# A change to a kernel

A Trainium2 kernel in raw Bass. Each change is traced through the code before it is run; then its result is given, and at the end why.

## The inputs

From the reference program:

~~~python
D_MODEL = 1024
BATCH = 1
SEQ = 512
DEPTH = 1
GRID_W = 64
CTX_LEN = 256
MIX_WIDTH = D_MODEL
HG_WIDTH = MIX_WIDTH // 2
HG_HEADS = 4
HG_KDIM = 128
HG_KEYS = HG_HEADS * HG_KDIM
HG_VDIM = HG_WIDTH // HG_HEADS
SC_WIDTH = MIX_WIDTH - HG_WIDTH
CONV_W = 3
CHUNK = 32
N_EXPERTS = 16
EC_CAPACITY = 2
EXPERT_DFF = 2 * D_MODEL
N_MOD = 6
EPS = 1e-6
IN_COLS = 3 * HG_KEYS + 2 * HG_WIDTH + 3 * SC_WIDTH
D_MIX = D_MODEL
HEAD_DIM = 64
RWKV_HEADS = 6
D_RWKV = RWKV_HEADS * HEAD_DIM
DECAY_LORA = 64
AAA_LORA = 64
GATE_LORA = 128
RWKV_LNX_EPS = 64e-5
MOBA_HEADS = 6
D_MOBA = MOBA_HEADS * HEAD_DIM
MOBA_BLOCK = 256
MOBA_TOPK = 3
MOBA_QCHUNK = 32
GMLP_GROUPS = 4
D_GMLP = GMLP_GROUPS * HEAD_DIM
GMLP_CHUNK = 128
D_FF = ((8 * D_MODEL // 3 + 255) // 256) * 256
NORM_EPS = 1e-6
A_COLS = 3 * D_RWKV + DECAY_LORA + AAA_LORA + GATE_LORA
B_COLS = 3 * D_MOBA
C_COLS = 2 * D_GMLP
D_IN = A_COLS + B_COLS + C_COLS
_first_inputs = second_inputs
_narrow_inputs = second_inputs
def setup_inputs(seed=0):
    out = dict(first_inputs(seed))
    for name, value in second_inputs(seed + 1).items():
        if name != "x":
            out[name + "_2"] = value
    for name, value in third_inputs(seed + 2).items():
        if name != "x":
            out[name + "_3"] = value
    return out
def setup_inputs(seed=0):
    import zlib
    import numpy as np
    out = dict(_drawn_inputs(seed))
    spreads = {}
    factors = {}
    for name, (base, spread) in spreads.items():
        noise = np.random.default_rng([zlib.crc32(name.encode()), seed]).standard_normal(out[name].shape)
        drawn = base * np.exp(spread * noise) if base else spread * noise
        out[name] = jnp.asarray(drawn.astype(out[name].dtype))
    for name, factor in factors.items():
        out[name] = (out[name] * factor).astype(out[name].dtype)
    return out
~~~

## The kernel

This version passes the check below. Parts that the changes do not touch are left out, as marked.

~~~python
from contextlib import ExitStack
import numpy as np
import concourse.bass as bass
from concourse import mybir
F32 = mybir.dt.float32
U32 = mybir.dt.uint32
I32 = mybir.dt.int32
ALU = mybir.AluOpType
ACT = mybir.ActivationFunctionType
AX = mybir.AxisListType
P = 128
D = 1024
# ... lines 13 to 70 left out
EXP_START = CHUNK0["experts"]
EXP_END = EXP_START + EXPERTS * EXP_CHUNKS
EXP_RING = 6
LENT0 = CHUNK0["wout2"] - 1
LENT1 = CHUNK0["wout2"] + 1
def slot_use(g):
    held = lambda slot: EXP_START // RING + (slot < EXP_START % RING)
    if g < EXP_START:
        return g % RING, g // RING + 1
    if g < EXP_END:
        n = g - EXP_START
        if n in LENT_ONCE:
            return LENT_ONCE[n], 1
        m = {4: 3, 6: 4, 7: 5}.get(n, n if n < 3 else n - len(LENT_ONCE))
        if m % EXP_RING < RING:
            return RING + m % EXP_RING, m // EXP_RING + 1
        slot = (EXP_START + m % EXP_RING) % RING
        return slot, held(slot) + m // EXP_RING + 1
    m = g - EXP_END
    slot = (EXP_START + 1 + m) % RING
    last = (EXPERTS * EXP_CHUNKS - len(LENT_ONCE)) // EXP_RING
    return slot, held(slot) + last + (slot == EXP_START % RING) + m // RING + 1
LENT_ONCE = {3: 6, 5: 7}
SCATTERED = (41, 42, 43, 50, 51, 52, 14, 15)
def deep_blocks(k_tiles):
    return [(k, min(4, (k_tiles - k) // 2)) for k in range(0, k_tiles, 8)]
def deep_places(k_tiles):
    places, chunk, at = {}, 0, 0
    for p in range(4):
        for b, (_, n) in enumerate(deep_blocks(k_tiles)):
            if at + 4 * n > WT:
                chunk, at = chunk + 1, 0
            places[p, b] = chunk, at
            at += 4 * n
    return places
VECTORS = [
    ("c2", 16), ("b_ada", 48), ("norm_mix", 8), ("norm_ffn", 8), ("norm_final", 8), ("lb", 16),
    ("hg_norm", 1), ("conv1", 12), ("w_router", 128),
    ("pre_mix", 8), ("mu", 11), ("w0", 3), ("a0", 3), ("k_k", 3), ("k_a", 3), ("r_k", 3),
    ("lnx_g", 3), ("lnx_b", 3), ("ln_g", 2), ("ln_b", 2), ("post_mix", 8), ("pre_ffn", 8),
    ("post_ffn", 8), ("w2a2", 384), ("g2", 384), ("ws", 512), ("bs", 256),
    ("mix_pre3", 8), ("q_norm", 3), ("kv_norm", 2), ("conv3", 248), ("conv_b", 8), ("ln3_g", 8),
    ("ln3_b", 8), ("b_pw2", 8), ("mix_post3", 8), ("mlp_pre3", 8), ("mlp_post3", 8),
]
CONSTANTS = [
    ("ident", 128), ("ones", 128), ("ones64", 128), ("lt", 128), ("le", 128), ("future", 128),
    ("swap", 128), ("eps", 4), ("invf", 1), ("sgn", 1),
    ("blk_le", 128), ("blk_ge", 128), ("iota", 512), ("reset", 512), ("tok", 4), ("own16", 16),
    ("vblk", 4), ("onerow", 512), ("mean", 128),
]
def offsets(parts):
    at, out = 0, {}
    for name, n in parts:
        out[name] = (at, n)
        at += n
    return out, at
VOFF, NV = offsets(VECTORS)
COFF, NC = offsets(CONSTANTS)
SILU_DONE, LORA_IN, ROTARY = 1, 2, 3
CONTEXT_KEYS, LOW_RANK = 1, 2
KEY_SUMS, Y_SUMS, CONV_SUM = 0, 3, 6
LEVELS_IN, POSITIONS_IN = 16, 32
class Semaphores:
    def __init__(self, nc, stack):
        self.nc, self.stack, self.known, self.seen = nc, stack, {}, {}
    def __getitem__(self, name):
        if name not in self.known:
            self.known[name] = self.stack.enter_context(self.nc.semaphore(name))
        return self.known[name]
    def next(self, reader, name, step=1):
        self.seen[reader, name] = self.seen.get((reader, name), 0) + step
        return self.seen[reader, name]
def three_blocks(nc, x_in, ctx_in, vec_in, const_in, levels_in, pos_in, w_in, out):
    with ExitStack() as stack:
        S = Semaphores(nc, stack)
        sb = lambda name, shape, dt=F32: stack.enter_context(nc.sbuf_tensor(name, shape, dt))
        ring = sb("ring", [P, RING, WT, P])
        X = sb("X", [P, KD, T])
        H = sb("H", [P, KD, T])
        A = sb("A", [P, ARENA, T])
        vec = sb("vec", [P, NV])
        con = sb("con", [P, NC])
        small = sb("small", [P, 512])
        PS = stack.enter_context(nc.psum_tensor("PS", [P, 8, T], F32))
        def vcol(name, j, n=1):
            return vec[:, VOFF[name][0] + j:VOFF[name][0] + j + n]
        def ccol(name, j=0, n=1):
            return con[:, COFF[name][0] + j:COFF[name][0] + j + n]
        ident, ones, ones64 = ccol("ident", 0, P), ccol("ones", 0, P), ccol("ones64", 0, P)
        eps = ccol("eps", 0)
        mean = ccol("mean", 0, P)
        MOD = small[:, 0:96].rearrange("p (m w) -> p m w", w=2)
        GM = small[:, 96:112].rearrange("p (k w) -> p k w", w=2)
        GF = small[:, 112:120]
        LB, OMLB = small[:, 120:128], small[:, 128:136]
        GAIN12 = small[:, 136:144]
        SILU_C = small[:, 136:152].rearrange("p (k w) -> p k w", w=2)
# ... lines 168 to 218 left out
        def weight_tile(name, n, wide=1):
            g = CHUNK0[name] + n // WT
            if n % WT == 0:
                chunk_loaded(nc.tensor, g)
            v = slot_view(slot_use(g)[0])[:, n % WT:n % WT + wide, :]
            return v.rearrange("p a b -> p (a b)") if wide > 1 else v[:, 0, :]
        def products(name, fs, k_tiles, moving, out_width=T, tile0=0):
            begun = False
            for f in fs:
                bank = open_bank(name, f)
                for k in range(k_tiles):
                    n = tile0 + (f - fs[0]) * k_tiles + k
                    mm = nc.tensor.matmul(bank[:, 0:out_width], weight_tile(name, n), moving(k),
# ... lines 232 to 255 left out
        def first_products(pe, name, raw, sums, norm_at=4):
            base = S.next("pe", "raw", 8) - 8
            banks = [open_bank(name, f) for f in range(4)]
            for k in range(8):
                pe.wait_ge(S["raw"], base + k + 1)
                for f in range(4):
                    mm = nc.tensor.matmul(banks[f], weight_tile(name, 8 * f + k), raw(k), start=k == 0, stop=k == 7)
# ... lines 263 to 270 left out
        def products_as_ready(pe, name, moving, signal):
            banks = [open_bank(name, f) for f in range(4)]
            for k in range(8):
                pe.wait_ge(S[signal], k + 1)
                for f in range(4):
                    mm = nc.tensor.matmul(banks[f], weight_tile(name, 8 * f + k), moving(k), start=k == 0, stop=k == 7)
# ... lines 277 to 288 left out
        def first_products_by_halves(pe, name, raw, mean1):
            base = S.next("pe", "raw", 16) - 16
            banks = [open_bank(name, f) for f in range(4)]
            for h in range(2):
                for k in range(8):
                    pe.wait_ge(S["raw"], base + 8 * h + k + 1)
                    for f in range(4):
                        mm = nc.tensor.matmul(banks[f][:, half_of(h)], weight_tile(name, 8 * f + k),
# ... lines 297 to 306 left out
        half_of = lambda h: slice(TC * h, TC * h + TC)
# ... lines 308 to 314 left out
        def products_by_halves(pe, name, k_tiles, moving, sq, f0=0):
            products(name, range(f0, 7), k_tiles, moving, tile0=f0 * k_tiles)
            for h in range(2):
                for k in range(k_tiles):
                    n = 7 * k_tiles + k
                    mm = nc.tensor.matmul(PS[:, 4 + 3 * h, half_of(h)], weight_tile(name, n), moving(k)[:, half_of(h)],
# ... lines 321 to 326 left out
        def other_products(name, moving, nf):
            rounds = (nf - 4) // (RING * WT // 8)
            f0 = 4 + rounds * (RING * WT // 8)
            if rounds > 1:
                products_loop(name, moving, rounds, f0=4)
                products(name, range(f0, nf), 8, moving, tile0=8 * f0)
            else:
                products(name, range(4, nf), 8, moving, tile0=32)
        def blocks(v):
            return v[:, 0:4], v[:, 4:8], v[:, 8:12], v[:, 12:16]
        FAST, at = {}, 0
# ... lines 338 to 516 left out
        def deep_input(name, b, half, t):
            k0, n = DEEP[name]["blocks"][b]
            return A[:, k0 + half * n:k0 + half * n + n, half_of(t)]
# ... lines 520 to 586 left out
        def deep_dve(dve, name, gain):
# ... lines 588 to 592 left out
            def sums(p, b):
                k0, n = d["blocks"][b]
                q = nb * p + b
                x = lambda half, t: deep_input(name, b, half, t)
# ... lines 597 to 701 left out
        def link(eng, engine, ins):
            ins.then_inc(S[f"{engine}_step"], 1)
            eng.wait_ge(S[f"{engine}_step"], S.next(engine, f"{engine}_step"))
# ... lines 705 to 707 left out
        def norm_sum(pe, sq, n, bank, stat=None):
# ... lines 709 to 712 left out
        def norm_power(act, bank, r, width, eps_col=None, scale=None):
# ... lines 714 to 722 left out
        MROW = lambda n: A[:, 49, n % 4 * P:(n % 4 + 1) * P]
# ... lines 724 to 800 left out
        def first_tensor(pe):
# ... lines 802 to 817 left out
            for n, f in enumerate(ORDER1):
# ... lines 819 to 821 left out
                for k in range(8):
                    if n == 0:
                        pe.wait_ge(S["h_ready"], base + k + 1)
                    w = weight_tile("win1", n * 8 + k)
# ... lines 826 to 839 left out
            def context_tokens(u):
# ... lines 841 to 843 left out
                for tt in range(2):
                    nc.tensor.transpose(PS[:, 4 + u % 2, tt * P:(tt + 1) * P],
                                        CF[:, (4 * d + h) * TC + tt * P:(4 * d + h) * TC + (tt + 1) * P], ident)
                    mm = nc.tensor.transpose(PS[:, 4 + u % 2, (2 + tt) * P:(3 + tt) * P],
                                             CVAL[:, h * TC + tt * P:h * TC + (tt + 1) * P], ident)
# ... lines 849 to 865 left out
            for f in range(3):
                if f == 2:
                    output_turn(HEADS1 - 1)
                for k in (0, 1, 2, 4, 5, 6):
                    if f == k == 0:
                        banks = [open_bank("wout1", 0), open_bank("wout1", 1), open_bank("wout1", 2)]
                    nc.tensor.matmul(banks[f], weight_tile("wout1", 8 * f + k), A[:, k, :], start=k == 0, stop=False)
            pe.wait_ge(S["mixed1"], HEADS1)
            for f in range(3):
                for k in (3, 7):
                    mm = nc.tensor.matmul(banks[f], weight_tile("wout1", 8 * f + k), A[:, k, :], start=False, stop=k == 7)
# ... lines 877 to 885 left out
            def tokens_first(k):
                bank = open_bank("tok1", k)
                for tt in range(TT):
                    mm = nc.tensor.transpose(bank[:, tt * P:(tt + 1) * P], H[:, k, tt * P:(tt + 1) * P], ident)
                mm.then_inc(S["product"], 1)
            for f in range(3, 8):
                products("wout1", [f], 8, lambda k: A[:, k, :], tile0=8 * f)
# ... lines 893 to 912 left out
            for tt in range(TT):
                mm = nc.tensor.transpose(PS[:, 7, tt * EXPERTS:(tt + 1) * EXPERTS], LRAW[:, tt * P:(tt + 1) * P],
                                         ident[0:EXPERTS, 0:EXPERTS])
# ... lines 916 to 919 left out
            for tt in range(TT):
                mm = nc.tensor.transpose(PS[0:EXPERTS, 7, tt * P:(tt + 1) * P], AFF[:, tt, :], ident)
            mm.then_inc(S["routed_pe"], 1)
            for k in range(2, 8):
                tokens_first(k)
            for n in range(20, 24):
                if n == 22:
                    pe.wait_ge(S["mod"], mods(21))
                ada_unit(pe, n, 4 + n % 2, "ada_g", 16 * (n - 20))
                if n % 2:
                    pe.wait_ge(S["ada_rows"], n + 1)
                    ada_turn(pe, n - 1, 4)
                    ada_turn(pe, n, 4, P + 2)
            pe.wait_ge(S["mod"], mods(23))
            pe.wait_ge(S["routed_dve"], 4)
            for tt in range(TT):
                mm = nc.tensor.transpose(PS[:, 7, tt * EXPERTS:(tt + 1) * EXPERTS], PLACED[:, tt * P:(tt + 1) * P],
                                         ident[0:EXPERTS, 0:EXPERTS])
            mm.then_inc(S["routed_pe"], 1)
            all_drained(pe, "tok1", 8)
            pe.wait_ge(S["pick"], 1)
            for k in range(8):
                gather_tile(pe, k, first=k == 0)
            experts_tensor(pe)
            for k in range(8):
                combine_tile(pe, k, EXPERTS // 2, bank=6)
        TF, LF, PR, CU, RE = a(32), a(33), a(34), a(35), a(46)
        TK, KI, KE, OT, KET, OSQ = a(38), a(45), a(47), a(48), a(50), a(51)
        QD = (a(41), a(42))
        ST = (a(36), a(37), a(43), a(44))
        SC = lambda h, d: a(ZF + 4 * d + h)
        VT = lambda h: a(I1 + h)
        CTOK = (a(51), a(52))
        TOTAL = (small[:, 220:236], small[:, 236:252])
        OSUM, ORR = small[:, 192:196], small[:, 196:200]
        by_tile = lambda v: v.rearrange("p (a b) -> p a b", b=P)
        late_dest = lambda i: a(dest1(LATE1[i // 2][i % 2]))
        late_index = lambda f: next(2 * c + pair.index(f) for c, pair in enumerate(LATE1) if f in pair)
        CONV_AT = {2: 0, 3: 1, 5: 2}
        def chunk_at(u, m):
            return m if u % 2 == 0 else NCHUNK1 - 1 - m
        def tile_at(u, g):
            return g if u % 2 == 0 else TT - 1 - g
        def mods(n):
            return n - 6 if n < 16 else 10 if n < 18 else 11 if n < 20 else 12 if n < 22 else 13
# ... lines 965 to 988 stand in the diff
            dve.wait_ge(S["ada_turned"], n0 + units)
            mod = MOD[:, 2 * n0:2 * (n0 + units), :].rearrange("p (n h) w -> p n h w", h=2)
            bias = vcol("b_ada", 2 * n0, 2 * units).rearrange("p (n h) -> p n h", h=2)
            for half in range(2):
                v = nc.vector.tensor_tensor(mod[:, :, half],
                                            PS[:, bank + half, col:col + 2 * units].rearrange("p (n w) -> p n w", w=2),
                                            bias[:, :, half].unsqueeze(2).to_broadcast([P, units, 2]), ALU.add)
            v.then_inc(S["mod"], 1)
        def late_product(pe, c, j, ks):
            for k in ks:
                if k == 0:
                    if c == 0:
                        drained(pe, "win1", 24 + j)
                    elif j == 0:
                        pe.wait_ge(S["mod"], mods(7 + c))
                    else:
                        pe.wait_ge(S["late_out"], 2 * c)
                mm = nc.tensor.matmul(PS[:, j, :], weight_tile("mix1", c * WT + 8 * j + k), H[:, k, :],
                                      start=k == 0, stop=k == 7)
                if j == k == 0:
                    mm.then_inc(S["chunk_used"], 1)
            if k == 7:
                mm.then_inc(S["late"], 1)
        def late_unit(pe, c):
            pe.wait_ge(S["late_out"], 2 * c + 1)
            ada_unit(pe, 8 + c, 0, "mix1", c * WT + 16)
        def late_act(act, c):
            for j in range(2):
                act.wait_ge(S["late"], 2 * c + j + 1)
                func = ACT.Silu if LATE1[c][j] < 20 else ACT.Copy
                nc.scalar.activation(late_dest(2 * c + j), PS[:, j, :], func).then_inc(S["late_out"], 1)
        def linear_attention_tensor(pe):
            pe.wait_ge(S["cstate"], 8)
            def values(h):
                for tt in range(TT):
                    mm = nc.tensor.transpose(PS[:, 7, tt * P:(tt + 1) * P], A[:, I1 + h, tt * P:(tt + 1) * P], ident)
                mm.then_inc(S["head_turn"], 1)
            def output_turn(h):
                pe.wait_ge(S["o_tok"], 2 * h + 2)
                for tt in range(TT):
                    mm = nc.tensor.transpose(PS[:, 7, tt * P:(tt + 1) * P], OT[:, tt * P:(tt + 1) * P], ident)
                mm.then_inc(S["head_turn"], 1)
            def keys(u):
                pe.wait_ge(S["qk"], u + 1)
# ... lines 1033 to 1036 left out
                for tt in range(TT):
                    mm = nc.tensor.transpose(PS[:, 7, tt * P:(tt + 1) * P], KE[:, tt * P:(tt + 1) * P], ident)
                mm.then_inc(S["ke_t"], 1)
            def scores(u):
                pe.wait_ge(S["ctok_out"], 8 + u + 1)
                for tt in range(TT):
                    s = slice(tt * P, (tt + 1) * P)
                    mm = nc.tensor.matmul(PS[:, 7, s], KI[:, s], QD[u % 2][:, s], start=True, stop=True)
                mm.then_inc(S["scores"], 1)
            def keys_values(u):
                if u:
                    pe.wait_ge(S["kv_used"], u)
                for g in range(TT):
                    tt = tile_at(u, g)
                    for c in range(4):
                        rows = slice(CHUNK1 * c, CHUNK1 * (c + 1))
                        mm = nc.tensor.matmul(PS[:, 3 + c, tt * P:(tt + 1) * P], KET[rows, tt * P:(tt + 1) * P],
                                              VT(u // 2)[rows, tt * P:(tt + 1) * P], start=True, stop=True)
                mm.then_inc(S["kv"], 1)
            def within(u):
# ... lines 1057 to 1060 left out
                for tt in range(TT):
                    s = slice(tt * P, (tt + 1) * P)
# ... lines 1063 to 1135 left out
        def output_squares(act, h):
            act.wait_ge(S["o_tok"], 2 * h + 1)
            for tt in range(TT):
                s = slice(tt * P, (tt + 1) * P)
# ... lines 1140 to 1171 left out
        def running_sums_dve(dve, u):
            dve.wait_ge(S["logf"], u + 1)
            link(dve, "dve", nc.vector.tensor_tensor_scan(PR, ccol("reset", 0, T), LF, 0.0, ALU.mult, ALU.add))
# ... lines 1175 to 1194 left out
        def linear_attention_dve(dve):
            def masked_scores(u):
                dve.wait_ge(S["scores"], u + 1)
                mask = ccol("blk_le" if u % 2 == 0 else "blk_ge", 0, P).unsqueeze(1).to_broadcast([P, TT, P])
# ... lines 1199 to 1296 left out
        def gather_tile(pe, k, i=None, i0=0, first=False):
            half = k // 4
            if k % 4 == 0 and i is not None:
                pe.wait_ge(S["comb_out"], i * 8 + (8 * i0 + 7 + half))
            for tt in range(TT):
                mm = nc.tensor.matmul(PS[:, 2 + half, k % 4 * P:(k % 4 + 1) * P], HTOK[:, tt, k * P:(k + 1) * P],
# ... lines 1303 to 1327 left out
        def expert_pair_tensor(pe, i, i0):
            g0 = CHUNK0["experts"] + 2 * EXP_CHUNKS * i0
            for b in range(2):
# ... lines 1331 to 1343 left out
                def turn(c):
                    pe.wait_ge(S["hid"], at(4, c + 3))
                    pe.wait_ge(S["turned_out"], at(4, c + 1))
                    for j in range(4):
                        mm = nc.tensor.matmul(PS[:, 4 + c % 2, j * CAP:(j + 1) * CAP],
                                              HID[:, c, j * P:(j + 1) * P], ident[0:CAP, 0:CAP],
                                              start=True, stop=True)
                    mm.then_inc(S["hid_turned"], 1)
                def down(c):
# ... lines 1353 to 1356 left out
                    for j in range(4):
                        for half in range(2):
                            mm = nc.tensor.matmul(PS[CAP * half:CAP * (half + 1), 6 + half, :], HT[:, 4 * c + j, :],
                                                  expert_tile(slot, 8 * j + 4 * half),
# ... lines 1361 to 1418 left out
        def pick_dve(at):
            slots = ccol("iota", 1, CAP)
# ... lines 1421 to 1431 left out
        def expert_pair_dve(dve, i, i0):
            column = lambda n, w: bass.ds(i * 2 + (2 * i0 + n), w) if i0 else slice(n, n + w)
# ... lines 1434 to 1438 left out
            for b in range(2):
# ... lines 1440 to 1451 left out
                else:
                    dve.wait_ge(S["pair"], i + (i0 + 1))
                    nc.vector.tensor_scalar(PUT, ccol("iota", 0, T), PAIR[:, 0:1], PAIR[:, 1:2], ALU.is_equal, ALU.mult
                                            ).then_inc(S["put"], 1)
                dve.wait_ge(S["chunk_used"], expert_chunks(i, 2 * EXP_CHUNKS * i0 + EXP_CHUNKS * (b + 1)))
                for half in range(2):
                    v = nc.vector.tensor_copy(YS[CAP * b:CAP * (b + 1), half * T:(half + 1) * T],
                                              PS[CAP * half:CAP * (half + 1), 6 + half, :])
                v.then_inc(S["y_out"], 1)
        def first_act(act):
            act.wait_ge(S["c2_in"], 16)
            nc.scalar.activation(SILU_C.rearrange("p a b -> p (a b)"), vcol("c2", 0, 16), ACT.Silu).then_inc(S["act_once"], 1)
# ... lines 1464 to 1467 left out
            act.wait_ge(S["ctx_in"], 16)
            norm_squares(act, lambda k: CX[:, k, :], lambda k: HC[:, k, :], 8)
            norm_power(act, PS[:, 6, 0:TC], RC, D)
            act.wait_ge(S["c_dve"], 1)
            link(act, "act", nc.scalar.activation(LB, LBD, ACT.Sigmoid))
            nc.scalar.activation(OMLB, LB, ACT.Identity, scale=-1.0, bias=ccol("ones", 0)).then_inc(S["c_act"], 1)
            for e, (f, w) in enumerate(WIN1):
                if on_act(f):
                    bank, done = product_ready(act, "win1", e)
                    func = ACT.Copy if f < 4 else ACT.Sigmoid
                    dst = CZ[:, (f - 4) * TC:(f - 3) * TC] if w else a(dest1(f))
                    nc.scalar.activation(dst, bank[:, 0:TC] if w else bank, func).then_inc(done, 1)
                if f == 11 and w:
                    act.wait_ge(S["c_dve"], 2)
                    nc.scalar.activation(CL, CF, ACT.Ln).then_inc(S["c_act"], 1)
                if f == 3:
                    act.wait_ge(S["c_dve"], 3)
                    nc.scalar.activation(CF, CF, ACT.Exp).then_inc(S["c_act"], 1)
            log_act(act, 0)
            decays_act(act, 0)
            late_act(act, 0)
            for u in range(8):
                act.wait_ge(S["ctok"], u + 1)
                if u >= 2:
                    act.wait_ge(S["ckv"], u - 1)
                nc.scalar.activation(CTOK[u % 2], PS[:, 4 + u % 2, :], ACT.Copy).then_inc(S["ctok_out"], 1)
            linear_attention_act(act)
            for k in range(8):
                drained(act, "wout1", k)
                if k >= 3:
                    act.wait_ge(S["sq_sum"], max(1, k - 3))
                nc.scalar.activation(SQ1[k % 3], X[:, k, :], ACT.Square).then_inc(S["sq_tile"], 1)
            act.wait_ge(S["routed_pe"], 2)
            link(act, "act", nc.scalar.activation(RSTD1, PS[:, 5, 64:68], ACT.Ln, bias=eps, scale=1.0 / D))
            nc.scalar.activation(RSTD1, RSTD1, ACT.Exp, scale=-0.5).then_inc(S["rexp"], 1)
            act.wait_ge(S["routed_dve"], 2)
            nc.scalar.activation(AFF, AFF, ACT.Exp).then_inc(S["rexp"], 1)
            act.wait_ge(S["rexp"], 1)
            for k in range(8):
                bank, done = product_ready(act, "tok1", k)
                for tt in range(TT):
                    v = nc.scalar.activation(HTOK[:, tt, k * P:(k + 1) * P], bank[:, tt * P:(tt + 1) * P], ACT.Identity,
                                             scale=RSTD1[:, tt:tt + 1])
                v.then_inc(done, 1)
            for n in range(20, 24):
# ... lines 1513 to 1519 stand in the diff
                    act.wait_ge(S["ada_turned"], n + 1)
                    for m in (n - 1, n):
                        for half in range(2):
                            o = P + 2 * (m % 2)
                            v = nc.scalar.activation(MOD[:, 2 * m + half, :], PS[:, 4 + half, o:o + 2], ACT.Identity,
                                                     bias=vcol("b_ada", 2 * m + half))
                    v.then_inc(S["mod"], 1)
            act.wait_ge(S["gath"], 2)
            gathered_act(act)
            experts_act(act)
        def convolution_dve(dve, k):
            grid = lambda t: t.rearrange("p (r w) -> p r w", w=GRID_W)
            dve.wait_ge(S["late_out"], max(late_index(f + k) for f in (20, 24, 28)) + 1)
            u, y, z = a(GC + k), a(GB + k), a(V1 + k)
            link(dve, "dve", nc.vector.tensor_tensor(u, u, z, ALU.mult))
            link(dve, "dve", nc.vector.tensor_scalar(z, u, vcol("conv1", 4 + k), None, ALU.mult))
            link(dve, "dve", nc.vector.scalar_tensor_tensor(grid(z)[:, :, 1:], grid(u)[:, :, :-1], vcol("conv1", k),
                                                            grid(z)[:, :, 1:], ALU.mult, ALU.add))
            link(dve, "dve", nc.vector.scalar_tensor_tensor(grid(z)[:, :, :-1], grid(u)[:, :, 1:], vcol("conv1", 8 + k),
                                                            grid(z)[:, :, :-1], ALU.mult, ALU.add))
            nc.vector.tensor_tensor(y, y, z, ALU.mult).then_inc(S["conv1"], 1)
        def first_dve(dve):
            for n in range(6):
                ada_rows_dve(dve, n, n % 2)
                if n in (3, 5):
                    dst, src, r = (H, X, RX) if n == 3 else (HC, CX, RC)
                    dve.wait_ge(S["rstd"], S.next("dve", "rstd"))
                    for k in range(8):
                        v = nc.vector.tensor_tensor(dst[:, k, :], src[:, k, :], r, ALU.mult)
                    link(dve, "dve", v)
            for n in range(6, 8):
                ada_rows_dve(dve, n, n % 2)
            dve.wait_ge(S["c2_in"], 16)
            ada_mod_dve(dve, 0, 8, 2, 0)
            dve.wait_ge(S["mod"], 1)
            for w in range(2):
                v = nc.vector.scalar_tensor_tensor(GM[:, :, w], MOD[:, 8:16, w], 1.0, vcol("norm_mix", 0, 8),
                                                   ALU.add, ALU.mult)
            link(dve, "dve", v)
            for k in range(8):
                for w, dst in enumerate((H, HC)):
                    v = nc.vector.tensor_scalar(dst[:, k, :], dst[:, k, :], GM[:, k, w:w + 1], MOD[:, k, w:w + 1],
                                                ALU.mult, ALU.add)
                v.then_inc(S["h_ready"], 1)
            dve.wait_ge(S["inputs"], 32)
            nc.vector.tensor_tensor(LBD, vcol("lb", 0, 8), vcol("lb", 8, 8), ALU.subtract).then_inc(S["c_dve"], 1)
            for e, (f, w) in enumerate(WIN1):
                if not on_act(f):
                    bank, done = product_ready(dve, "win1", e)
                    dst = CZ[:, (f - 4) * TC:(f - 3) * TC] if w else a(dest1(f))
                    nc.vector.tensor_copy(dst, bank[:, 0:TC] if w else bank).then_inc(done, 1)
            all_drained(dve, "win1", 24)
            dve.wait_ge(S["c_act"], 1)
            c = lambda t, b: t[:, b * TC:(b + 1) * TC]
            for b in range(8):
                v = nc.vector.tensor_scalar(c(CF, b), c(CKEY, b), OMLB[:, b:b + 1], LB[:, b:b + 1], ALU.mult, ALU.add)
            link(dve, "dve", v)
            nc.vector.tensor_scalar(CKEY, CF, -1.0, 1.0, ALU.mult, ALU.add).then_inc(S["c_dve"], 1)
            dve.wait_ge(S["c_act"], 2)
            for b in range(8):
                v = nc.vector.tensor_tensor_scan(c(CF, b), ccol("onerow", 0, TC), c(CL, b), 0.0, ALU.mult, ALU.add)
            link(dve, "dve", v)
            for b in range(8):
                if b < 4:
                    link(dve, "dve", nc.vector.tensor_copy(DUMMYC, c(CF, b)[:, TC - 1:TC]))
                    v = nc.vector.tensor_scalar(c(CF, b), c(CF, b), DUMMYC, -1.0, ALU.subtract, ALU.mult)
                else:
                    v = nc.vector.tensor_tensor(c(CF, b), c(CF, b), c(CL, b), ALU.subtract)
                if b < 7:
# ... lines 1589 to 1606 left out
            nc.vector.tensor_copy(GATES[:, :, 0:1], ccol("tok", 0, TT).unsqueeze(2))
# ... lines 1608 to 1612 left out
            for k in range(8):
# ... lines 1614 to 1620 left out
                if k == 1:
                    dve.wait_ge(S["shift"], 1)
                    link(dve, "dve", nc.vector.tensor_copy(SHIFT_C, PS[0:EXPERTS, 5, 0:1]))
                    nc.vector.tensor_scalar(SHIFT_D, ident[0:EXPERTS, 0:EXPERTS], SHIFT_C, None, ALU.mult
# ... lines 1625 to 1650 left out
            link(dve, "dve", nc.vector.tensor_tensor_scan(PLACED, ccol("onerow", 0, T)[0:EXPERTS, :], TAKEN, 0.0,
# ... lines 1652 to 1779 left out
        def block1_norms_act(act):
# ... lines 1781 to 1789 left out
            nc.scalar.activation(R2, PS[:, 6, :], ACT.Ln, bias=ccol("eps", 3))
# ... lines 1791 to 1826 left out
        def attention_tensor(pe, h0, heads, parts, v_tok, rows):
# ... lines 1828 to 1836 left out
            for h in range(heads):
                for qt in range(TT):
# ... lines 1839 to 1842 left out
                    for kt in range(qt + 1):
                        mm = nc.tensor.transpose(PS[:, 4 + u % 2, kt * P:(kt + 1) * P], PROB[:, qt, kt * P:(kt + 1) * P], ident)
# ... lines 1845 to 1850 left out
                o = PS[rows(h), 6 + h % 2, :]
# ... lines 1852 to 1867 left out
        def att_leave(act, h0, h, bank, dest, rows):
            act.wait_ge(S["att_out"], h0 + h + 1)
            nc.scalar.activation(dest, PS[rows, bank, :], ACT.Copy).then_inc(S["att_heads"], 1)
        def att_max(dve, h0, u, scale, bank):
# ... lines 1872 to 1874 left out
            link(dve, "dve", nc.vector.tensor_tensor(own, own, ccol("future", 0, P), ALU.add))
# ... lines 1876 to 1883 left out
        def attention_act(act, h0, heads, scale, dest, rows):
            units = TT * heads
            for u in range(units):
# ... lines 1887 to 1889 left out
                if u % TT == 2 and u >= TT:
                    h = u // TT - 1
                    att_leave(act, h0, h, 6 + h % 2, dest(h), rows(h))
            att_turned(act, h0, units - 1, 4 + (units - 1) % 2, PT_)
            att_leave(act, h0, heads - 1, 6 + (heads - 1) % 2, dest(heads - 1), rows(heads - 1))
# ... lines 1895 to 1900 left out
        half64 = lambda h: slice(64 * (h % 2), 64 * (h % 2) + 64)
# ... lines 1902 to 1928 left out
        def moba_steps(pe, u0):
            for u in (u0, u0 + 1):
# ... lines 1931 to 1933 left out
                for kt in range(u % TT + 1):
                    mm = nc.tensor.transpose(PS[:, 5 + u % 2, kt * P:(kt + 1) * P], MPROB[u % TT][:, kt * P:(kt + 1) * P], ident)
# ... lines 1936 to 1955 left out
        def low_rank_tensor(p):
            if p == LORA_PAIR:
# ... lines 1958 to 1961 left out
                for f in range(6):
                    bank = open_bank("lora2", f)
                    rows = slice(0, 64) if f < 3 else slice(64, 128)
                    nc.tensor.matmul(bank, vec[rows, VOFF["w2a2"][0] + f % 3 * P:VOFF["w2a2"][0] + (f % 3 + 1) * P],
                                     A[rows, LO, :], start=True, stop=True).then_inc(S["product"], 1)
# ... lines 1967 to 2012 left out
        def second_dve(dve):
# ... lines 2014 to 2035 left out
            nc.vector.tensor_tensor(as_tiles(WS), as_tiles(vcol("ws", 0, 512)),
                                    ccol("le", 0, P).unsqueeze(1).to_broadcast([P, 4, P]), ALU.mult)
# ... lines 2038 to 2090 left out
        def rwkv_tensor(pe):
            def late_query(j):
                for k in range(8):
                    mm = nc.tensor.matmul(PS[:, j, :], weight_tile("win2", 176 + 8 * j + k), H[:, k, :],
# ... lines 2095 to 2104 left out
            for j in range(3):
                for tt in range(TT):
                    mm = nc.tensor.transpose(PS[:, 1 + j, tt * P:(tt + 1) * P], a(MV + j)[:, tt * P:(tt + 1) * P], ident)
# ... lines 2108 to 2111 left out
            for j in range(2):
                for tt in range(TT):
                    mm = nc.tensor.transpose(PS[:, 6 + j, tt * P:(tt + 1) * P], a(MG + j)[:, tt * P:(tt + 1) * P], ident)
# ... lines 2115 to 2125 left out
            def turned(p):
                pe.wait_ge(S["prep"], p + 1)
                for n, src in enumerate((VT2 + p, BI[p], KX[p]), 3 * p):
                    if n >= 2:
                        pe.wait_ge(S["tok"], n - 1)
                    for c in range(4):
                        mm = nc.tensor.transpose(PS[:, 4 + n % 2, c * P:(c + 1) * P], a(src)[:, c * P:(c + 1) * P], ident)
                    mm.then_inc(S["tok_turn"], 1)
            def within(h):
                rows, p = half64(h), h // 2
                for c in range(4):
# ... lines 2137 to 2139 left out
                    s = slice(c * P, (c + 1) * P)
                    rhs = KR[p][rows, c, :, :].rearrange("p q t -> p (q t)")
                    nc.tensor.matmul(PS[:, m % 4, 0:256], a(BI[p])[rows, s], rhs, start=True, stop=True)
                    nc.tensor.matmul(PS[:, m % 4, 256:512], a(KX[p])[rows, s], rhs, start=True, stop=True
# ... lines 2144 to 2156 left out
            for g in range(2):
                for j in range(3):
# ... lines 2159 to 2161 left out
                    for c in range(4):
                        mm = nc.tensor.transpose(PS[:, 3 + q % 5, c * P:(c + 1) * P], SC2[3 * g + j][:, c, 0, :], ident)
                    mm.then_inc(S["xnx"], 1)
                for n in range(1, INV_LEVELS):
# ... lines 2166 to 2171 left out
                    for j in range(3):
                        pe.wait_ge(S["nx_out"], (g * (INV_LEVELS - 1) + n - 1) * 3 + j + 1)
                        for turned in (0, 1) if n < INV_LEVELS - 1 else (1,):
# ... lines 2175 to 2177 left out
                            for c in range(4):
                                t = slice(c * P, (c + 1) * P)
# ... lines 2180 to 2185 left out
            for c in range(4):
                if c:
                    pe.wait_ge(S["state"], c)
                for h in range(6):
                    rows, p, i = half64(h), h // 2, slice(64 * h, 64 * h + 64)
                    o = PS[:, h % 2, p * 64:p * 64 + 64]
                    if c:
                        nc.tensor.matmul(o, KR[p][rows, c, 0, :], STATE[rows, p, :], start=True, stop=False)
# ... lines 2194 to 2197 left out
                for h in range(6):
                    i = slice(64 * h, 64 * h + 64)
# ... lines 2200 to 2203 left out
                if c < 3:
                    for h in range(6):
                        rows, p, i = half64(h), h // 2, slice(64 * h, 64 * h + 64)
                        o = PS[rows, 1, p * 64:p * 64 + 64]
# ... lines 2208 to 2212 left out
                for h in range(6):
                    rows, p, i = half64(h), h // 2, slice(64 * h, 64 * h + 64)
                    o = PS[rows, 2, p * P:(p + 1) * P]
                    if c:
                        nc.tensor.matmul(o, STATE[rows, p, :], KR[p][rows, c, 1, :], start=True, stop=False)
# ... lines 2218 to 2223 left out
            def others(f):
                for k in (6, 7, 3, 4, 5):
                    mm = nc.tensor.matmul(banks[f], weight_tile("wout2", 8 * f + k), a(MIX2[k]), start=k == 6, stop=False)
# ... lines 2227 to 2253 left out
            for p in range(3):
# ... lines 2255 to 2257 left out
                for f in range(3):
                    mm = nc.tensor.matmul(banks[f], weight_tile("wout2", 8 * f + p), a(MIX2[p]), start=False, stop=p == 2)
                    if p == 2:
                        mm.then_inc(S["product"], 1)
        def rwkv_act(act):
# ... lines 2263 to 2275 left out
            for p in range(3):
                nc.scalar.activation(a(KINV[p]), a(KINV[p]), ACT.Exp, scale=-0.5, bias=ccol("eps", 2)).then_inc(S["kk_inv"], 1)
# ... lines 2278 to 2303 left out
            wide_ident = ident.unsqueeze(1).to_broadcast([P, 4, P])
# ... lines 2305 to 2331 left out
            for p in range(3):
                act.wait_ge(S["summed"], S.next("act", "summed"))
                v = nc.scalar.activation(a(34 + p), PS[:, 4 + p, :], ACT.Ln, bias=ccol("eps", 1), scale=1.0 / 64)
# ... lines 2335 to 2349 left out
        def rwkv_dve(dve):
# ... lines 2351 to 2404 left out
            def masked(m0, m1):
                pairs = lambda v: v.rearrange("p (r w) -> p r w", r=2)
                mask = ccol("lt", 0, 2 * P).unsqueeze(1).to_broadcast([P, 2, 2 * P])
# ... lines 2408 to 2483 left out
        full = lambda h: slice(0, P)
        mla_parts = lambda h: [(a(QN + h), a(KN + h)),
                               (A[half64(h), QR + h // 2, :], A[half64(h), KROPE, :])]
        def third_tensor(pe):
            first_products_by_halves(pe, "win3a", RAW, lambda: deep_mean(pe, "ffout2", 1))
            moving = normed_input(pe)
            products("win3a", range(4, 6), 8, moving, tile0=32)
            norm_sum(pe, lambda k: a(24 + k), 3, PS[:, 5, :])
            norm_sum(pe, lambda k: a(27 + k), 2, PS[:, 6, :])
            products("win3a", range(6, 8), 8, moving, tile0=48)
            def swapped(j):
                src = KROPE if j == 0 else QR + j - 1
                nc.tensor.matmul(PS[:, ROPE_BANK[j], :], ccol("swap", 0, P), a(src), start=True, stop=True
# ... lines 2497 to 2499 left out
            products("uqkv3", range(12, 14), 2, lambda k: a(CKV + k), tile0=36)
# ... lines 2501 to 2504 left out
            products("uqkv3", range(14, 20), 2, lambda k: a(CKV + k), tile0=40)
            pe.wait_ge(S["roped"], 1)
            swapped(4)
            for f in range(20, 28):
                half, tt = (f - 20) // TT, (f - 20) % TT
                bank = open_bank("uqkv3", f)
                for k in range(2):
                    n = 52 + 4 * (2 * half + k)
                    mm = nc.tensor.matmul(bank, a(CKV + k)[:, tt * P:(tt + 1) * P], weight_tile("uqkv3", n, 4),
# ... lines 2514 to 2527 left out
            products("win3b", range(26, 28), 8, lambda k: H[:, k, :], tile0=26 * 8)
            norm_sum(pe, lambda k: a(GLU_A + k), 8, PS[:, 5, :])
            products("win3b", range(28, 30), 8, lambda k: H[:, k, :], tile0=28 * 8)
            products_as_ready(pe, "pw3", lambda k: a(GLU_B + k), "conv_act")
            products("pw3", range(4, 8), 8, lambda k: a(GLU_B + k), tile0=32)
# ... lines 2533 to 2587 left out
        def third_uqkv(f):
            if f < 20:
                return a(QN + f if f < 8 else QR + f - 8 if f < 12 else KN + f - 12)
            half, tt = (f - 20) // TT, (f - 20) % TT
            return VTOK3[:, tt, half * T:(half + 1) * T]
        def third_dve(dve):
# ... lines 2594 to 2598 left out
            link(dve, "dve", nc.vector.tensor_scalar(a(ANG), a(ANG), ccol("invf", 0), None, ALU.mult))
# ... lines 2600 to 2613 left out
            link(dve, "dve", nc.vector.tensor_scalar(a(SIN), a(SIN), ccol("sgn", 0), None, ALU.mult))
# ... lines 2615 to 2729 left out
    for (p, b), (chunk, at) in places.items():
# ... lines 2731 to 2739 left out
def weight_stream(i):
# ... lines 2741 to 2753 left out
    half = f.shape[1] // 2
    pairs = np.stack([f[:, :half].reshape(D, NFF2, P), f[:, half:].reshape(D, NFF2, P)], axis=2).reshape(D, -1)
# ... lines 2756 to 2764 left out
    w3b = w3[:, 960:].reshape(D, -1, P)[:, ORDER3].reshape(D, -1)
    out += [chunks(tiles_fk(w)) for w in (i["w_o_attn_3"][0], w3b, i["w_pw2_3"][0], i["w_out_3"][0],
                                          i["w_ff1_3"][0])]
    out += [deep_weights_laid(i["w_ff2_3"][0])]
    return np.concatenate(out, axis=0)
def vectors(i):
    col = {
        "c2": np.stack([columns(i["c"][0]), columns(i["c_ctx"])], axis=2).reshape(P, 16),
        "b_ada": columns(i["b_ada"][0]), "norm_mix": columns(i["norm_mix"][0]),
        "norm_ffn": columns(i["norm_ffn"][0]), "norm_final": columns(i["norm_final"]),
        "lb": columns(i["lb_logits"]), "hg_norm": columns(i["hg_norm"][0]), "conv1": columns(i["conv_w"][0]),
        "w_router": i["w_router"][0].reshape(KD, P, EXPERTS).transpose(1, 0, 2).reshape(P, -1),
        "pre_mix": columns(i["pre_mix_g_2"][0]), "mu": columns(i["rwkv_mu_2"][0]), "w0": columns(i["rwkv_w0_2"][0]),
        "a0": columns(i["rwkv_a0_2"][0]), "k_k": columns(i["rwkv_k_k_2"][0]), "k_a": columns(i["rwkv_k_a_2"][0]),
        "r_k": columns(i["rwkv_r_k_2"][0]), "lnx_g": columns(i["rwkv_lnx_g_2"][0]),
        "lnx_b": columns(i["rwkv_lnx_b_2"][0]), "ln_g": columns(i["gmlp_ln_g_2"][0]),
        "ln_b": columns(i["gmlp_ln_b_2"][0]), "post_mix": columns(i["post_mix_g_2"][0]),
        "pre_ffn": columns(i["pre_ffn_g_2"][0]), "post_ffn": columns(i["post_ffn_g_2"][0]),
        "w2a2": np.concatenate([i["rwkv_w2_2"][0], i["rwkv_a2_2"][0]], axis=0), "g2": i["rwkv_g2_2"][0],
        "ws": i["gmlp_w_s_2"][0].transpose(2, 0, 1).reshape(P, -1),
        "bs": np.repeat(i["gmlp_b_s_2"][0].reshape(2, 2, 1, P), 64, axis=2).transpose(1, 2, 0, 3).reshape(P, -1),
        "mix_pre3": columns(i["norm_mix_pre_3"][0]), "q_norm": columns(i["q_norm_3"][0]),
        "kv_norm": columns(i["kv_norm_3"][0]),
        "conv3": i["conv_w_3"][0, :, 0].reshape(TAPS3, KD, P).transpose(2, 1, 0).reshape(P, -1),
        "conv_b": columns(i["conv_b_3"][0]), "ln3_g": columns(i["conv_ln_g_3"][0]),
        "ln3_b": columns(i["conv_ln_b_3"][0]), "b_pw2": columns(i["b_pw2_3"][0]),
        "mix_post3": columns(i["norm_mix_post_3"][0]), "mlp_pre3": columns(i["norm_mlp_pre_3"][0]),
        "mlp_post3": columns(i["norm_mlp_post_3"][0]),
    }
    for name, n in VECTORS:
        assert col[name].shape == (P, n), name
    return np.ascontiguousarray(np.concatenate([col[name] for name, _ in VECTORS], axis=1))
def constants():
    r = np.arange(P)
    row, colm = r[:, None], r[None, :]
    f = lambda a: np.broadcast_to(a, (P, a.shape[-1])).astype(np.float32)
    level, levelt = [], []
    for n in range(INV_LEVELS):
        b = 1 << n
        m = (row // (2 * b) == colm // (2 * b)) & (row % (2 * b) >= b) & (colm % (2 * b) < b)
        level.append(m)
        levelt.append(m.T)
    swap = row == np.where(colm % 64 < 32, colm + 32, colm - 32)
    j = r % 32
    c = {
        "ident": f(row == colm), "ones": f(np.ones((P, P))), "ones64": f(row // 64 == colm // 64),
        "le": f(row <= colm), "lt": f(row < colm),
        "blk_le": f((row // 32 == colm // 32) & (row <= colm)),
        "blk_ge": f((row // 32 == colm // 32) & (row >= colm)),
        "future": f(np.where(colm > row, -1e30, 0.0)), "swap": f(swap),
        "iota": f(np.arange(T)[None]), "reset": f((np.arange(T) % CHUNK1 != 0)[None]),
        "tok": f(row + P * np.arange(4)[None]), "own16": f(row == np.arange(16)[None]),
        "vblk": f(row // 32 == np.arange(4)[None]),
        "eps": f(np.array([[1e-6, 64e-5, 20 * np.log(2) / 2, 1e-12]])),
        "invf": (10000.0 ** (-(2 * j.astype(np.float32)) / 64)).astype(np.float32)[:, None],
        "sgn": np.where(r % 64 < 32, -1.0, 1.0).astype(np.float32)[:, None],
        "onerow": f(np.ones((1, T))), "mean": f(np.full((P, P), 1.0 / D)),
    }
    for name, n in CONSTANTS:
        assert c[name].shape == (P, n), name
    c = np.concatenate([c[name] for name, _ in CONSTANTS], axis=1)
    return np.ascontiguousarray(c), f(np.concatenate(level + levelt, axis=1))
def kernel(**inputs):
    import concourse.bacc as _bacc
    from concourse.bass_utils import run_bass_kernel_spmd as _run
    i = {n: np.asarray(a) for n, a in inputs.items()}
    const, levels = constants()
    arrays = {
        "x": i["x"][0].T.reshape(KD, P, T).transpose(1, 0, 2),
        "ctx": i["ctx"][0].T.reshape(KD, P, TC).transpose(1, 0, 2),
        "vec": vectors(i), "const": const, "levels": levels, "pos": i["positions_3"], "weights": weight_stream(i),
    }
    arrays = {f"in_{n}": np.ascontiguousarray(a) for n, a in arrays.items()}
    nc = _bacc.Bacc("TRN2", target_bir_lowering=False, num_devices=1)
    args = [nc.dram_tensor(n, a.shape, mybir.dt.from_np(a.dtype), kind="ExternalInput").ap() for n, a in arrays.items()]
    out = nc.dram_tensor("out_y", (P, KD, T), F32, kind="ExternalOutput").ap()
    three_blocks(nc, *args, out)
    got = _run(nc, [arrays], core_ids=[0]).results[0]["out_y"]
    return np.ascontiguousarray(got.transpose(1, 0, 2).reshape(1, D, T).transpose(0, 2, 1))
~~~

## The check

Each version is built for the chip and then run in the instruction-level simulator with its race detector on. The run must end, and the outputs must be finite and agree with the reference within bounds. A version can fail by a data race, a semaphore race, a deadlock, NaN or inf, wrong values, a read of memory that it has not written, or a refusal by the build. The simulator fills memory that was never written with NaN and refuses most reads of bytes that still belong to an earlier tile.

## Change 1, to the kernel above

~~~diff
--- before.py
+++ after.py
@@ -965,24 +965,27 @@
         def ada_unit(pe, n, bank, name, tile0):
             for k in range(8):
                 for half in range(2):
-                    mm = nc.tensor.matmul(PS[64 * half:64 * half + 2, bank, 0:P], SILU_C[:, k, :],
-                                          weight_tile(name, tile0 + 2 * k + half), start=k == 0, stop=k == 7)
+                    at = 64 * half + 32 * (k % 2)
+                    mm = nc.tensor.matmul(PS[at:at + 2, bank, 0:P], SILU_C[:, k, :],
+                                          weight_tile(name, tile0 + 2 * k + half), start=k < 2, stop=k >= 6,
+                                          tile_position=(0, at))
                     if (tile0 + 2 * k + half) % WT == 0:
                         mm.then_inc(S["chunk_used"], 1)
             mm.then_inc(S["ada"], 1)
         def ada_turn(pe, n, bank, col=P):
             pe.wait_ge(S["ada_rows"], n + 1)
             for half in range(2):
-                rows = slice(64 * half, 64 * half + 2)
-                mm = nc.tensor.matmul(PS[:, bank + half, col:col + 2], MROW(n)[rows, :], ident[rows, rows],
-                                      start=True, stop=True)
+                for odd in range(2):
+                    rows = slice(64 * half + 32 * odd, 64 * half + 32 * odd + 2)
+                    mm = nc.tensor.matmul(PS[:, bank + half, col:col + 2], MROW(n)[rows, :], ident[rows, rows],
+                                          start=odd == 0, stop=odd == 1, tile_position=(64 * half + 32 * odd, 0))
             mm.then_inc(S["ada_turned"], 1)
         def ada_rows_dve(dve, n, bank):
             dve.wait_ge(S["ada"], n + 1)
             if n >= 4:
                 dve.wait_ge(S["ada_turned"], n - 3)
             for half in range(2):
-                rows = slice(64 * half, 64 * half + 2)
+                rows = slice(64 * half, 64 * half + 34)
                 v = nc.vector.tensor_copy(MROW(n)[rows, :], PS[rows, bank, 0:P])
             v.then_inc(S["ada_rows"], 1)
         def ada_mod_dve(dve, n0, units, bank, col=P):
@@ -1513,7 +1516,7 @@
                 act.wait_ge(S["ada"], n + 1)
                 act.wait_ge(S["ada_turned"], n - 3)
                 for half in range(2):
-                    rows = slice(64 * half, 64 * half + 2)
+                    rows = slice(64 * half, 64 * half + 34)
                     v = nc.scalar.activation(MROW(n)[rows, :], PS[rows, 4 + n % 2, 0:P], ACT.Copy)
                 v.then_inc(S["ada_rows"], 1)
                 if n % 2:
~~~

### Trace

1. The diff, in order.
   - `ada_unit`: each `half` is split by parity of `k`. Even `k` goes to `PS[64*half:64*half+2, bank, 0:P]`, odd `k` to `PS[64*half+32:64*half+34, bank, 0:P]`. `start` becomes `k < 2`, `stop` becomes `k >= 6`, and `tile_position=(0, at)` is given. The `chunk_used` and `ada` increments stay.
   - `ada_turn`: each `half` now has two matmuls with K=2 rows, at partitions 64·half and 64·half+32. They accumulate into the same `PS[:, bank + half, col:col + 2]`, with a row `tile_position`.
   - `ada_rows_dve`: the copy from PSUM to `MROW(n)` widens from 2 partitions to 34, `slice(64*half, 64*half+34)`.
   - The ScalarE copy for `n` in 20..23 widens the same way, on banks 4 and 5.

2. `ada_unit` by hand, unit n with `tile0`.
   - k=0: half 0 gives at=0, half 1 gives at=64, `start=True`.
   - k=1: at=32 and 96, `start=True`.
   - k=2..5: `start=False`, at alternating by parity.
   - k=6: at=0 and 64, k=7: at=32 and 96, `stop=True`.
   
   So four groups are open at once in one bank, each in its own 32-partition quadrant. Would the k=1 `start` clear the bits of the k=0 groups? The Trainium skill's PSUM page says a `first_mm` clears the bank only over the quadrants that the matmul writes, and M=2 rounds up to 32 partitions, that is one quadrant. Quadrants 0, 1, 2 and 3 are therefore independent, and the sums stay whole.

3. Legality of the operands there. Stationary `SILU_C[:, k, :]` is 128×2, moving is a 128×128 weight tile, the output is 2×128 fp32 at partition 0, 32, 64 or 96. Each column position equals the output's start partition and the row position is 0, as the operands start at partition 0. No refusal follows from the printed lines.

4. Semaphores of `ada_unit`. The `chunk_used` increment fires when `(tile0 + 2*k + half) % WT == 0`, exactly as before, once per chunk met. `ada` goes up on the last matmul, k=7 half 1. Does its completion cover the k=6 matmuls in other column tiles? Matmuls start and complete in program order on TensorE, so the last increment covers all sixteen.

5. Who writes what `ada_rows_dve` now reads? For half 0, `rows = slice(0, 34)`, and `PS[0:34, bank, 0:P]` covers partitions 0..33. `ada_unit` writes partitions 0, 1, 32 and 33. Partitions 2..31 are not outputs of any of its matmuls. For half 1 the read is 64..97, and the written ones are 64, 65, 96 and 97, leaving 66..95. So 30 of 34 partitions in each copy need another writer.

   Could the matmul fill the remainder of its quadrant? With M=2 the output access pattern names two partitions. On inactive partitions of a written quadrant the status bit is set but the data is untouched, so nothing is placed in 2..31.

6. Could an earlier instruction have written banks 0 and 1? In `first_dve`, `for n in range(6): ada_rows_dve(dve, n, n % 2)` is the opening statement, so n=0 reads bank 0 and n=1 reads bank 1. DVE waits only on `S["ada"] >= 1` at n=0. Another early PSUM use that is printed is `norm_power(act, PS[:, 6, 0:TC], RC, D)`, in bank 6. The `win1` products need `h_ready`, which DVE raises only after all of `ada_rows_dve` for n=0..7. They cannot come before the n=0 copy. Turned columns go to `col` P onward, not 0:P, so `ada_turn` would not fill columns 0:128 either. Lines 802 to 817 of `first_tensor` and lines 168 to 218 are left out; no printed line clears PSUM. On what is printed, partitions 2..31 and 66..95 of bank 0, columns 0:128, hold never-written memory at the first copy.

7. Does it matter that those rows are unused? `ada_turn` takes `MROW(n)[rows, :]` with two rows at 0, 32, 64 or 96, so the junk in rows 2..31 and 66..95 of `MROW` never enters a sum. The final values would be unaffected. Yet the copy itself is a read of bytes that nothing wrote, which the check lists as a failure on its own, and the fill is NaN, which the copy would carry into `A[:, 49, ...]`. This is a certain event at n=0, half 0, in the first DVE work of the kernel.

8. `MROW` writes: `A[0:34, 49, 0:128]` and `A[64:98, 49, ...]` per n % 4. Before, rows 0, 1, 64 and 65 of the same slot were written; the reuse wait `ada_turned >= n - 3` is unchanged and covers the turn of n − 4, the only reader printed. The wider rows lie in the same slot, so no new unordered neighbour is seen.

9. `ada_turn` by hand, half 0: odd 0 at row tile 0, `start=True`, writes `PS[:, bank, col:col+2]` over 128 partitions; odd 1 at row tile 32, `start=False`, `stop=True`, adds to the same address. The identity block `ident[rows, rows]` is 2×2 ones on the diagonal for both. Arithmetically even and odd sums add, which is the intended total. But different row tiles may not access one PSUM bank at the same time, and the skill's PSUM page reports silently wrong sums for 1 to 2 columns on hardware. Here N is 2 and nothing separates the pair. Formerly the two row positions went to different banks, `bank + half`. This is a second hazard. Whether the race detector sees it cannot be told from the code, and it comes after the first copy, since `ada_turn` begins with `pe.wait_ge(S["ada_rows"], n + 1)`.

10. The ScalarE hunk: n=20..23 read `PS[rows, 4 + n % 2, 0:P]`. By then banks 4 and 5 have held full-height outputs, such as the `context_tokens` transposes to `PS[:, 4 + u % 2, ...]` for u=0..7. The wide read there meets stale but written values, and only the four written rows are used later. `MROW` is again ordered by `ada_turned >= n - 3`. That hunk closes.

11. Weighing. The column-tile accumulation holds and the semaphore counts are unchanged. The first fault met is the DVE copy at n=0, reading partitions 2..31 of bank 0 that no printed instruction has written. It is certain on every schedule unless an unseen line fills PSUM. The row-tile pair sharing a bank ranks second, being later. The forecast is a refusal of the uninitialised PSUM read.

Verdict before the run: it reads memory that it has not written, or goes out of bounds (chance of passing: 13 in 100).

### Result

The version read memory that it had not written, or went out of bounds.

~~~text
RuntimeError: Attempt to read data for psum tensor PS (id: 1) accessed memory that's partially uninitialized
~~~

## Trying a fix

Steps 5 and 6 found this fault: the message's partially uninitialized `PS` is bank 0 at the first 34-row DVE copy, where only four rows were written. Each copy must take just the two-row results at 0, 32, 64 and 96; the ScalarE copy has the same slip.

~~~diff
--- before.py
+++ after.py
@@ -985,6 +985,6 @@
             if n >= 4:
                 dve.wait_ge(S["ada_turned"], n - 3)
-            for half in range(2):
-                rows = slice(64 * half, 64 * half + 34)
+            for at in range(0, P, 32):
+                rows = slice(at, at + 2)
                 v = nc.vector.tensor_copy(MROW(n)[rows, :], PS[rows, bank, 0:P])
             v.then_inc(S["ada_rows"], 1)
@@ -1516,6 +1516,6 @@
                 act.wait_ge(S["ada"], n + 1)
                 act.wait_ge(S["ada_turned"], n - 3)
-                for half in range(2):
-                    rows = slice(64 * half, 64 * half + 34)
+                for at in range(0, P, 32):
+                    rows = slice(at, at + 2)
                     v = nc.scalar.activation(MROW(n)[rows, :], PS[rows, 4 + n % 2, 0:P], ACT.Copy)
                 v.then_inc(S["ada_rows"], 1)
~~~

Four copies per unit read exactly the rows that `ada_unit` writes and fill exactly those that `ada_turn` reads. `ada_rows` still rises once, on the last copy, so no count moves. The remaining risk is the pair of row tiles that accumulate into one bank in `ada_turn`, which the first fault kept from running; queue order should give the right sum in the simulator. A pass is likely. Chance of passing: 84 in 100.

The patched version failed with a data race.

~~~text
PsumBankConflict: PSUM bank conflict (core 0): PE WRITE(PS) and the earlier PE WRITE(PS) both use PSUM bank 2, partitions 0-31, and nothing orders them: the earlier instruction is PE instruction #33 and engine PE is only synchronized with PE instructions through #16. PSUM collision: two Tensor Engine matmuls from different row tiles (stationary operands at SBUF partitions 0 and 32, tiling mode 32x128) write the same PSUM bank quadrant (partitions 0-127 and 0-127) without ordering. The PE array runs different row tiles of one tiling mode concurrently; on trn2 this is NRT error 1004 (PSUM_COLLISION) at 4 or more fp32 columns per matmul and silently wrong sums at 1-2 columns. Order the two with a semaphore wait, or put them on different banks. (neuron-cc's scheduler fences such pairs, in a pass concourse does not run; Tile serializes the accesses to each PSUM bank.)
[cut]
~~~

### A second try, on top of the first

The uninitialised read is gone, and a second fault that it hid now shows, the one step 9 foresaw. In `ada_turn` the `odd` loop issues a matmul from row tile 0 and then one from row tile 32 into one bank, here bank 2, columns `col:col + 2`. PE is synchronised only through #16 while the earlier writer is #33, so nothing orders them; rows 64 and 96 meet likewise in `bank + 1`. The next unit's row tile 0 also follows the last unit's row tile 32 into that bank. Separate banks would leave two PSUM inputs to add, so semaphore waits are used: both even matmuls finish before the odd ones start, and each unit waits for the one before. The message is cut at its end.

~~~diff
--- before.py
+++ after.py
@@ -975,6 +975,11 @@
         def ada_turn(pe, n, bank, col=P):
             pe.wait_ge(S["ada_rows"], n + 1)
-            for half in range(2):
-                for odd in range(2):
+            if n:
+                pe.wait_ge(S["ada_turned"], n)
+            for odd in range(2):
+                if odd:
+                    mm.then_inc(S["ada_even"], 1)
+                    pe.wait_ge(S["ada_even"], n + 1)
+                for half in range(2):
                     rows = slice(64 * half + 32 * odd, 64 * half + 32 * odd + 2)
                     mm = nc.tensor.matmul(PS[:, bank + half, col:col + 2], MROW(n)[rows, :], ident[rows, rows],
~~~

Each odd matmul now starts after `ada_even` reaches `n + 1`, and each unit after `ada_turned` reaches `n`, so both pairs of row tiles are ordered in every bank. PE waits only on its own earlier increments, which should not deadlock if units are turned once each in order, as the other `ada_turned` waits assume. One more semaphore is needed; the total in use is not printed. An unseen call out of order is the main risk, judged small. Chance of passing: 85 in 100.

The patched version passed the check.

The pass bears out both rules; the patched version was not run on a chip. The patch cures both faults and gives up the overlap of even and odd turns. No run tested the wait between units or the ScalarE hunk alone. Try 1's "same slip" is too strong there: banks 4 and 5 already held written values (step 10). The first message names neither bank nor copy, so "bank 0" is likely. Try 1 counted on queue order, which the check does not accept as an order between two row tiles; whether it gives the right sum was not shown.

## Why change 1 failed

The first rule comes from the check: a read of PSUM bytes that were never written is refused, whether or not the values are used later. Before the change, each copy took just the two rows that one column group had written.

The second rule comes from the next message: two matmuls from different row tiles of one tiling mode may not write one bank quadrant without an order between them, and issue order gives none. Before the change, each `half` used one row tile and its own bank, `bank + half`.

On a chip (not run) the junk rows would do no harm: the failing `ada_turn` reads only `MROW` rows that were written. For this read, only the checker objects.

The trace in hindsight. The forecast was right. Steps 5 and 6 decided it. Step 6 is false in "Turned columns go to `col` P onward, not 0:P": `ada_mod_dve(dve, 0, 8, 2, 0)` reads turned columns 0..15, in banks 2 and 3. Those turns leave banks 0 and 1 alone, so its conclusion, limited to what is printed, holds. Step 6 also leaned on left-out lines, so which copy was refused remains likely rather than shown.

Step 9's second fault was real: it stopped the first try. Step 9 left open whether the race detector sees it; it does, and the lack of an order was enough.

To carry over. When a PSUM copy is widened to span several column tiles, list the partitions each matmul's output names and check that every partition in between has a writer before the first copy, even if nothing uses those rows later. When matmuls from different row tiles of one tiling mode write one bank quadrant, whether or not they share columns, put a semaphore wait between them or give them different banks.
